# A change to a kernel

A Trainium2 kernel in Tile. Each change is traced through the code before it is run; then its result is given, and at the end why.

## The inputs

From the reference program:

~~~python
D_MODEL = 1024
BATCH = 1
SEQ = 512
DEPTH = 1
GRID_W = 64
N_HEADS = 16
HEAD_DIM = D_MODEL // N_HEADS
ATTN_WIDTH = N_HEADS * HEAD_DIM
WIN_ROWS = 8
WIN_COLS = 16
Q_COLS = 16
K_COLS = 32
N_CBLK = GRID_W // Q_COLS
LRU_WIDTH = D_MODEL
LRU_BLOCKS = 16
LRU_BLOCK = LRU_WIDTH // LRU_BLOCKS
LRU_C = 8.0
CONV_W = 4
CONV_LEFT = 2
D_FF = 2816
FFN_RES = 0.5
EPS = 1e-6
IN_WIDTH = 2 * LRU_WIDTH + 3 * ATTN_WIDTH + 2 * D_MODEL
DEPTH_2 = 2
HEAD_DIM_2 = 64
SC_WIDTH = 512
SC_TAPS = 3
DA_HEADS = 8
DA_WIDTH = DA_HEADS * HEAD_DIM_2
DA_PAIRS = ((128, 1), (512, 4), (2048, 16))
CC_WIDTH = 512
CC_TAPS = 31
SB_HEADS = 8
SB_WIDTH = SB_HEADS * HEAD_DIM_2
BLOCK_Q = 128
FFN_TAPS = 3
REL_BUCKETS = 32
REL_MAX_DIST = 2048
N_EVEN = (DEPTH_2 + 1) // 2
N_ODD = DEPTH_2 // 2
EVEN_IN = 3 * SC_WIDTH + 3 * DA_WIDTH
EVEN_MIX = SC_WIDTH + DA_WIDTH
ODD_IN = 2 * CC_WIDTH + 3 * SB_WIDTH
ODD_MIX = CC_WIDTH + SB_WIDTH
_drawn_inputs = setup_inputs
def setup_inputs(seed=0):
    out = dict(first_inputs(seed))
    for name, value in second_inputs(seed + 1).items():
        if name != "x":
            out[name + "_2"] = value
    return out
def setup_inputs(seed=0):
    import zlib
    import numpy as np
    out = dict(_drawn_inputs(seed))
    spreads = {}
    factors = {'norm_ffn1': 3.245,
     'norm_mix': 3.57,
     'q_norm': 8.0,
     'k_norm': 8.0,
     'rel_pos_bias': 14.614,
     'norm_ffn2': 13.157,
     'b_cc_2': 133.9,
     'ln_cc_b_2': 200.0,
     'b_ffn_conv_2': 123.933,
     'conv_b': 2.892,
     'norm_g_2': 18.804,
     'rel_bias_2': 63.088,
     'ln_cc_g_2': 64.0}
    for name, (base, spread) in spreads.items():
        noise = np.random.default_rng([zlib.crc32(name.encode()), seed]).standard_normal(out[name].shape)
        drawn = base * np.exp(spread * noise) if base else spread * noise
        out[name] = __import__('jax').numpy.asarray(drawn.astype(out[name].dtype))
    for name, factor in factors.items():
        out[name] = (out[name] * factor).astype(out[name].dtype)
    return out
~~~

## The kernel

This version passes the check below. Parts that the changes do not touch are left out, as marked.

~~~python
import math
from contextlib import ExitStack
import numpy as np
import concourse.bass as bass
import concourse.tile as tile
from concourse import mybir
F32 = mybir.dt.float32
F32R = mybir.dt.float32r
AF = mybir.ActivationFunctionType
ALU = mybir.AluOpType
PSUM = bass.MemoryType.PSUM
DRAM = bass.MemoryType.DRAM
P = 128
S = 512
D = 1024
KD = D // P
DFF = 2816
KF = DFF // P
EPS = 1e-6
NEG = -1.0e30
NH = 16
DH = 64
CAUSAL = [(0, n + 1) for n in range(4)]
GELU_C = math.sqrt(2.0 / math.pi)
WARM = 10
HALVES = (slice(0, S // 2), slice(S // 2, S))
WHOLE = slice(0, S)
class Split:
    def __init__(self, raw, lo):
        self.raw, self.lo, self.shape = raw, lo, raw.shape
    def __getitem__(self, i):
        return Split(self.raw[i], self.lo[i])
    def rearrange(self, *a, **kw):
        return Split(self.raw.rearrange(*a, **kw), self.lo.rearrange(*a, **kw))
class Net:
    def __init__(self, ctx, tc, ins):
        self.ctx, self.tc, self.nc, self.ins = ctx, tc, tc.nc, ins
        pool = lambda name, **kw: ctx.enter_context(tc.tile_pool(name=name, **kw))
        self.cp = pool("const", bufs=1)
# ... lines 40 to 56 left out
        self.V = self.cp.tile([P, n], F32, name="vecs")
        nc.sync.dma_start(self.V[:, 0:KD], ins["vecs"][:, 0:KD])
        self.XA = self.xp.tile([P, KD, S], F32, name="x")
        self.X = [self.XA[:, k, :] for k in range(KD)]
        self.ones = self.cp.tile([P, P], F32, name="ones")
        nc.vector.memset(self.ones, 1.0)
        self.epst = self.cp.tile([P, 1], F32, name="epst")
        nc.vector.memset(self.epst, EPS)
        self.ident = self.cp.tile([P, P], F32, name="ident")
# ... lines 66 to 70 left out
    def consts(self):
        self.nc.sync.dma_start(self.V[:, KD:], self.ins["vecs"][:, KD:])
        self.nc.sync.dma_start(self.ident, self.ins["ident"])
        self.spread = self.cp.tile([P, P], F32, name="spread")
        self.nc.vector.tensor_scalar(self.spread, self.ident, -0.5, None, ALU.mult)
    def psum(self, kind="m", bank=None):
        if kind == "o":
            self.turn = 1 - self.turn if bank is None else bank
            return self.ps[kind].tile([P, S], F32, name="pso", tag=f"o{self.turn}", bufs=1)
        return self.ps[kind].tile([P, S], F32, name=f"ps{kind}", tag=kind)
    def vec(self, name, i):
        o, n = VEC_OFF[name]
        return self.V[:, o + i : o + i + 1]
    def tmp(self, name="t", n=S, dt=F32):
        return self.tp.tile([P, n], dt, name=name, tag="t")
    def wload(self, src, alloc=None, cuts=None):
        nc = self.nc
        n = math.prod(src.shape[1:])
        src, second = (src.raw, src.lo) if isinstance(src, Split) else (src, None)
        raw = self.wp.tile([P, 1024], F32, name="raw", tag="raw", bufs=3)
        if cuts is None:
            dst = raw[:, :n]
            if len(src.shape) == 3:
                dst = dst.rearrange("p (m k) -> p m k", m=src.shape[1])
            nc.sync.dma_start(dst, src)
        if alloc is None:
            his = [self.wp.tile([P, 1024], F32R, name="whi", tag="whi", bufs=3)[:, :n]]
            los = [self.wp.tile([P, 1024], F32R, name="wlo", tag="wlo", bufs=3)[:, :n]]
        else:
            his, los = alloc()
        if cuts is not None:
            his, los = ([t[:, a:b] for a, b in zip((0,) + cuts, cuts)] for t in (his[0], los[0]))
        out, c0 = [], 0
        for hi, lo in zip(his, los):
            c = slice(c0, c0 + hi.shape[1])
            if cuts is not None:
                nc.sync.dma_start(raw[:, c], src[:, c])
                self.load_x(HALVES[0], c0 // P, c.stop // P)
            nc.scalar.copy(hi, raw[:, c])
            if second is not None:
                dst = lo
                if len(src.shape) == 3:
                    dst = dst.rearrange("p (m k) -> p m k", m=src.shape[1])
                nc.sync.dma_start(dst.bitcast(F32), second)
            else:
                nc.vector.tensor_tensor(out=lo, in0=raw[:, c], in1=hi.bitcast(F32), op=ALU.subtract)
            out += [(hi[:, f : f + P], lo[:, f : f + P]) for f in range(0, hi.shape[1], P)]
            c0 = c.stop
        return out
    def presplit(self, name):
        nc, src = self.nc, self.ins[name]
        lo = self.dp.tile(list(src.shape), F32, name=name + "_lo")
        self.ins[name] = Split(src, lo)
        for m in range(src.shape[0]):
            raw = self.wp.tile([P, 1024], F32, name="raw", tag="raw", bufs=3)
# ... lines 126 to 133 left out
    def split(self, pool, src, tag, name="sp", bufs=None, eng=None):
        nc = self.nc
        hi = pool.tile([P, S], F32R, name=name + "h", tag=tag, bufs=bufs)
        lo = pool.tile([P, S], F32R, name=name + "l", tag=tag, bufs=bufs)
        nc.scalar.copy(hi, src)
        (eng or nc.vector).tensor_tensor(out=lo, in0=src, in1=hi.bitcast(F32), op=ALU.subtract)
        return hi, lo
    def mm3(self, out, w, x, start, stop):
        nc = self.nc
        nc.tensor.matmul(out, w[0], x[0], start=start, stop=False)
        nc.tensor.matmul(out, w[1], x[0], start=False, stop=False)
        nc.tensor.matmul(out, w[0], x[1], start=False, stop=stop)
    def mmk(self, out, w, acts, ks, c, first, last):
        for k in ks:
            self.mm3(out, w[k - min(ks)], [a[:, c] for a in acts[k]], k == first, k == last)
    def proj(self, src, acts, kind="m", key=None):
        if key in self.ready:
            return self.ready.pop(key)
        ps = self.psum(kind)
        K = len(acts)
        for k0 in range(0, K, 8):
            ks = range(k0, min(K, k0 + 8))
            w = self.wload(src[:, k0 * P : ks.stop * P])
            ks = self.order or ks
            self.mmk(ps, w, acts, ks, WHOLE, ks[0] if self.order else 0, ks[-1] if self.order else K - 1)
        return ps
    def begin(self, tiles, allocs=(), before=lambda c: None, after=lambda: None, first=None):
# ... lines 161 to 178 left out
    def finish(self, src, acts, split, evac, after, pool=None, first=0):
        K = len(acts)
# ... lines 181 to 186 left out
        if pool is not None:
            n1 = (K - first) * P
            alloc = lambda: [[pool.tile([P, n1], F32R, name=nm, tag="w", bufs=2 * split)] for nm in ("oh", "ol")]
# ... lines 190 to 205 left out
    def stat(self, t, c, first, of="x", direct=False):
        nc = self.nc
        if direct:
            sq = self.tp.tile([P, S // 2], F32, name="sq", tag="sq", bufs=2)
            for h in HALVES:
                if c.start <= h.start < c.stop:
                    nc.scalar.activation(sq, t[:, h], AF.Square)
                    self.sums(sq, h, c, of)
            return
        if first and c.start == 0:
            self.acc[of] = self.tp.tile([P, S], F32, name="acc", tag="acc", bufs=1)
        acc = self.acc[of]
        if first:
            nc.scalar.activation(acc[:, c], t[:, c], AF.Square)
        else:
            sq = self.tmp("sq")
            nc.scalar.activation(sq[:, c], t[:, c], AF.Square)
            nc.vector.tensor_tensor(out=acc[:, c], in0=acc[:, c], in1=sq[:, c], op=ALU.add)
    def stat2(self, ts, c):
        nc = self.nc
        sq = [self.tp.tile([P, S // 2], F32, name="sq", tag="sq", bufs=2) for _ in ts]
        for q, t in zip(sq, ts):
            nc.scalar.activation(q, t[:, c], AF.Square)
        nc.vector.tensor_tensor(out=sq[0], in0=sq[0], in1=sq[1], op=ALU.add)
        self.sums(sq[0], c, c, "x")
    def sums(self, sq, h, c, of):
        new = (of, c.start) not in self.st
        if new:
            self.st[of, c.start] = self.psum("t")
        st = self.st[of, c.start]
        for i, b in enumerate(range(h.start // P, h.stop // P)):
            self.nc.tensor.matmul(
                st[:, b : b + 1], sq[:, i * P : (i + 1) * P], self.ones[:, 0:1], start=new and i == 0, stop=True,
                skip_group_check=True)
    def rnorm(self, of, n, R, c):
        nc = self.nc
        if of in self.acc:
            self.sums(self.acc[of][:, c], c, c, of)
            if c.stop == S:
                del self.acc[of]
        st = self.st.pop((of, c.start))
        b0, b1 = c.start // P, c.stop // P
        T = lambda nm: self.tp.tile([P, 4], F32, name=nm, tag="sm", bufs=8)[:, b0:b1]
        v, u, r, y = T("v"), T("u"), T("r"), T("y")
        nc.vector.tensor_scalar(v, st[:, b0:b1], 1.0 / n, EPS, ALU.mult, ALU.add)
        nc.scalar.activation(u, st[:, b0:b1], AF.Sqrt, bias=self.epst, scale=1.0 / n)
        nc.vector.reciprocal(r, u)
        for b in range(b1 - b0):
            i = slice(b, b + 1)
            nc.vector.scalar_tensor_tensor(y[:, i], r[:, i], v[:, i], r[:, i], ALU.mult, ALU.mult)
        nc.vector.scalar_tensor_tensor(r, y, -3.0, r, ALU.add, ALU.mult)
        bc = self.psum("t")
        for b in range(b0, b1):
            nc.tensor.matmul(
                bc[:, b * P : (b + 1) * P], r[:, b - b0 : b - b0 + 1].to_broadcast([P, P]), self.spread,
                start=b == b0, stop=True, skip_group_check=True)
        if R is not None:
            nc.scalar.copy(R[:, c], bc[:, c])
        return bc
    def new_R(self):
        return self.tp.tile([P, S], F32, name="R", tag="R", bufs=2)
    def alloc_h(self):
        self.H = [[self.hp.tile([P, S], F32R, name=n, tag="h") for n in ("hh", "hl")] for _ in range(KD)]
    def h_scaled(self, spec, k, c):
        nc = self.nc
        g = self.vec(spec[1], spec[2] + k)
        hi, lo = self.H[k]
        nc.scalar.activation(hi[:, c], self.X[k][:, c], AF.Copy, scale=g)
        nc.vector.scalar_tensor_tensor(lo[:, c], self.X[k][:, c], g, hi[:, c].bitcast(F32), ALU.mult, ALU.subtract)
    def prep(self, spec, c):
# ... lines 276 to 284 left out
        R = self.rnorm("x", D, None, c)
# ... lines 286 to 294 left out
    def load_x(self, c, k0=0, k1=KD):
        x = self.ins["x"].rearrange("k p s -> p k s")
        for k in range(k0, k1, 4):
            ks = slice(k, min(k1, k + 4))
            self.nc.sync.dma_start(self.XA[:, ks, c], x[:, ks, c])
    def first_prep(self, spec):
        for c in HALVES:
            self.load_x(c)
        self.alloc_h()
        for k in range(KD):
            self.h_scaled(spec, k, WHOLE)
        for k in range(KD):
            self.stat(self.X[k], WHOLE, k == 0)
    def updated(self, nxt, m, c, last=False):
        if nxt[0] == "end":
            return self.nc.sync.dma_start(self.out[m][:, c], self.X[m][:, c])
        if nxt[0] == "scaled":
            if m == 0 and c.start == 0:
                self.alloc_h()
            self.h_scaled(nxt, m, c)
        self.stat(self.X[m], c, m == 0, "x", last)
    def post(self, mix, gname, g0, nxt, c):
        nc = self.nc
        R = self.rnorm("mix", D, None, c)
# ... lines 319 to 335 left out
    def first_begin(self, tiles, allocs):
        spec = PREP["f1"]
        def before(c):
            if c.start:
                self.load_x(c)
                scaled(c)
        def scaled(c):
            for k in range(KD):
                self.h_scaled(spec, k, c)
        def after():
            self.consts()
            for k in range(KD):
                self.stat(self.X[k], WHOLE, k == 0)
            self.prep(spec, WHOLE)
        self.alloc_h()
        self.begin(tiles, allocs, before, after, lambda: scaled(HALVES[0]))
    def ffn(self, up, down, nxt, conv=None, post=None, extra=None):
        nc, tc = self.nc, self.tc
        with tc.tile_pool(name="mida", bufs=KD) as sa, tc.tile_pool(name="mid", bufs=2 * KF - KD) as sp:
            with tc.tile_pool(name="ft", bufs=2) as fp:
                part = lambda nm: [sp.tile([P, S], F32R, name=nm, tag="s") for _ in range(2)]
# ... lines 357 to 363 left out
                R = self.R
                if conv is not None:
                    pads = [fp.tile([P, S + 2], F32, name=f"pad{i}", bufs=1) for i in range(2)]
# ... lines 367 to 370 left out
                for j in range(KF):
                    pg = self.proj(up[2 * j], h, "m", key=(up.tensor.name, 2 * j))
                    pu = self.proj(up[2 * j + 1], h, "o", key=(up.tensor.name, 2 * j + 1))
                    gp = fp.tile([P, S], F32, name="gp", tag="gp")
# ... lines 375 to 385 left out
                    md = fp.tile([P, S], F32, name="md", tag="md")
# ... lines 387 to 392 left out
            with tc.tile_pool(name="fm", bufs=KD) as mp:
                mix = {}
                def evac(m, ps, c, last=False):
                    if post is None:
                        t = self.tmp("dx")
                        nc.vector.scalar_tensor_tensor(t[:, c], ps, 0.5, R[:, c], ALU.mult, ALU.mult)
                        nc.vector.tensor_tensor(out=self.X[m][:, c], in0=self.X[m][:, c], in1=t[:, c], op=ALU.add)
                        self.updated(nxt, m, c, last)
                    else:
                        if m not in mix:
                            mix[m] = mp.tile([P, S], F32, name="mix", tag="mix")
                        nc.vector.tensor_tensor(out=mix[m][:, c], in0=ps, in1=R[:, c], op=ALU.mult)
                        self.stat(mix[m], c, m == 0, "mix", last)
                def after(c):
                    if post is not None:
                        self.post(mix, *post, nxt, c)
                    self.prep(nxt, c)
                self.finish(down, mids, 3 if nxt[0] == "normed" else 2, evac, after)
    def attention(self, ap, Q, K, V, blocks, step, logits, out, mask=None, lag=1, bank=None):
        nc = self.nc
        W, todo = [], [(a, b) for a in range(2) for b in range(4)]
        ps = {}
        for t in range(len(todo) + lag + 1):
# ... lines 416 to 426 left out
            if lag <= t < len(todo) + lag:
# ... lines 428 to 430 left out
                if b == 0:
                    W.append([ap.tile([P, 3 * step + 4, P], F32R, name=f"p{i}", tag=f"p{i}", bufs=2) for i in "hl"])
# ... lines 433 to 438 left out
                nc.scalar.copy(ph, src)
                nc.vector.tensor_tensor(out=pl, in0=src, in1=ph.bitcast(F32), op=ALU.subtract)
            if t in (4 + lag, 8 + lag):
                a = int(t > 4 + lag)
# ... lines 443 to 454 left out
                out(a, o[0:DH], o[DH:P])
            yield
    def values(self, ap, v):
        nc = self.nc
        vt = self.psum("t")
        for b in range(4):
            c = slice(b * P, (b + 1) * P)
            nc.tensor.transpose(vt[:, c], v[:, c], self.ident)
        src = vt.rearrange("p (g a d) -> p g a d", a=2, d=DH)
        V = ap.tile([P, 4, 2, 2, DH], F32R, name="v", tag="v", bufs=2)
        nc.scalar.copy(V[:, :, :, 0], src)
        nc.vector.tensor_tensor(out=V[:, :, :, 1], in0=src, in1=V[:, :, :, 0].bitcast(F32), op=ALU.subtract)
        return V
    @staticmethod
    def some(gen, n):
        for _ in range(n):
            if next(gen, StopIteration) is StopIteration:
                return
            yield
    @staticmethod
    def chain(*gens):
        for g in gens:
            if g is not None:
                yield from g
    @staticmethod
    def weave(*gens):
        live = [[g, n, 0] for g, n in gens if g is not None and n]
        while any(i < n for _, n, i in live):
            e = min((e for e in live if e[2] < e[1]), key=lambda e: (e[2] + 0.5) / e[1])
            next(e[0], None)
            e[2] += 1
        for g, _, _ in live:
            for _ in g:
                pass
    def softmax(self, ap, bias):
        nc = self.nc
        def f(a, b, ps, n):
            l = ap.tile([P, n], F32, name="l", tag="l", bufs=2)
            m = ap.tile([P, 1], F32, name="m", tag="m", bufs=8)
            bb = bias(a, b)
            nc.vector.tensor_tensor_reduce(l, ps[:, :n], bb, -1.0, 3.0e38, ALU.add, ALU.min, m)
            den = ap.tile([P, 1], F32, name="den", tag="m", bufs=8)
            nc.scalar.activation(l, l, AF.Exp, bias=m, scale=-1.0, accum_out=den)
            rd = ap.tile([P, 1], F32, name="rd", tag="m", bufs=8)
            nc.vector.reciprocal(rd, den)
            nc.vector.tensor_scalar(l, l, rd, None, ALU.mult)
            return l
        return f
    def stack_q(self, ap, q, bufs):
        nc = self.nc
        Q = []
        for a in range(2):
            z, y = slice(a * DH, (a + 1) * DH), slice((1 - a) * DH, (2 - a) * DH)
            t = ap.tile([P, S], F32R, name="qs", tag="q", bufs=bufs)
            nc.scalar.activation(t[z], q[z], AF.Copy, scale=0.125)
            nc.vector.scalar_tensor_tensor(t[y], q[z], 0.125, t[z].bitcast(F32), ALU.mult, ALU.subtract)
            Q.append(t)
        return Q
    def stack_k(self, ap, k, bufs, copy):
        nc = self.nc
        K = []
        for a in range(2):
            z, y = slice(a * DH, (a + 1) * DH), slice((1 - a) * DH, (2 - a) * DH)
            kh = ap.tile([P, S], F32R, name="kh", tag="k", bufs=bufs)
            kl = ap.tile([P, S], F32R, name="kl", tag="k", bufs=bufs)
            nc.scalar.copy(kh[z], k[z])
            nc.vector.tensor_tensor(out=kl[z], in0=k[z], in1=kh[z].bitcast(F32), op=ALU.subtract)
            nc.scalar.copy(kh[y], kh[z])
            copy(kl[y], kl[z])
            K.append((kh, kl))
        return K
    def softplus_neg(self, pool, lam, n):
        nc = self.nc
        T = lambda nm: pool.tile([P, n], F32, name=nm)
# ... lines 529 to 547 left out
    def lru_conv(self, lp, pad, ps, m):
        nc = self.nc
        nc.scalar.copy(pad[:, 2 : S + 2], ps)
        xc = lp.tile([P, S], F32, name="xc", tag="xc", bufs=1)
        w = lambda t: self.vec("conv_w", t * KD + m)
        nc.scalar.activation(xc, pad[:, 0:S], AF.Identity, bias=self.vec("conv_b", m), scale=w(0))
        for t in range(1, 4):
            nc.vector.scalar_tensor_tensor(xc, pad[:, t : t + S], w(t), xc, ALU.mult, ALU.add)
        return xc, self.split(lp, xc, "xs", "xs", 2)
    def lru_gates(self, lp, d, m, xc, xs, gw, p2, m4, hb, th):
        nc = self.nc
        pr = []
        for g in range(2):
            ps = self.psum("m")
            self.mm3(ps, gw[2 * d + g], xs, True, True)
            t = th if g == 0 else lp.tile([P, S], F32, name="wx", tag="wx", bufs=2)
            bi = (2 * d + g) * KD + m
            nc.scalar.activation(t, ps, AF.Tanh, bias=hb[:, bi : bi + 1], scale=0.5)
            pr.append(t)
        i = d * KD + m
        wx = pr[1]
        e1 = lp.tile([P, S], F32, name="e1", tag="e1", bufs=1)
# ... lines 570 to 572 left out
        nq = lp.tile([P, S], F32, name="nq", tag="nq", bufs=2)
# ... lines 574 to 579 left out
    def lru_scan(self, yp, st):
        nc = self.nc
        for th, a, wx in st:
            nc.vector.scalar_tensor_tensor(wx, wx, -0.25, th, ALU.mult, ALU.mult)
        (_, a0, w0), (_, a1, w1) = st
        hs = yp.tile([P, S], F32, name="hs", tag="hs", bufs=KD)
        nc.vector.tensor_tensor_scan(w0, a0, w0, 0.0, ALU.mult, ALU.add)
        nc.vector.tensor_tensor_scan(w1[:, ::-1], a1[:, ::-1], w1[:, ::-1], 0.0, ALU.mult, ALU.add)
        nc.vector.tensor_tensor(out=hs, in0=w0, in1=w1, op=ALU.add)
        return hs
    def gelu_times(self, hs, ps):
        nc = self.nc
        gr = self.tmp("gr")
        nc.scalar.copy(gr, ps)
        t = self.tmp("g2")
        nc.scalar.activation(t, gr, AF.Square)
        nc.vector.tensor_scalar(t, t, 0.044715, 1.0, ALU.mult, ALU.add)
        nc.vector.tensor_tensor(out=t, in0=t, in1=gr, op=ALU.mult)
        nc.scalar.activation(t, t, AF.Tanh, scale=GELU_C)
        nc.vector.scalar_tensor_tensor(t, t, 1.0, gr, ALU.add, ALU.mult)
        nc.vector.tensor_tensor(out=hs, in0=t, in1=hs, op=ALU.mult)
    def sigm2(self, ps):
        s = self.tmp("sg")
        self.nc.scalar.activation(s, ps, AF.Tanh, scale=0.5)
        return s
    def mixer1(self, nxt):
        nc, tc, ins = self.nc, self.tc, self.ins
        w_in = ins["w_in"]
        with ExitStack() as ctx:
            pool = lambda name, bufs: ctx.enter_context(tc.tile_pool(name=name, bufs=bufs))
            c1, yp = pool("m1c", 1), pool("m1y", KD)
            inner = ctx.enter_context(ExitStack())
            lp, ap = (inner.enter_context(tc.tile_pool(name=n, bufs=2)) for n in ("m1l", "m1a"))
            h = self.H
# ... lines 614 to 616 left out
            part = lambda i: [flat(ap.tile([P, 10, P], F32R, name="b" + i, tag="p" + i, bufs=2))]
            self.begin(
                [(("q", 0), w_in[2 * KD]), (("k", 0), w_in[3 * KD]), (("xr", 0), w_in[0]), (("v", 0), w_in[6 * KD])],
                [lambda: (part("h"), part("l"))])
            lo, ln = VEC_OFF["lam"]
            p2, m4 = self.softplus_neg(c1, self.V[:, lo : lo + ln], ln)
            bo, bn = VEC_OFF["b_gates"]
            hb = c1.tile([P, bn], F32, name="hb")
            nc.vector.tensor_scalar(hb, self.V[:, bo : bo + bn], 0.5, None, ALU.mult)
            heads = c1.tile([P, 2], F32, name="heads")
            nc.sync.dma_start(heads, ins["heads"])
            t = self.wp.tile([P, 1024], F32, name="raw", tag="raw", bufs=3)
            nc.sync.dma_start(t[0:48], ins["sel"])
            sel = c1.tile([48, 1024], F32R, name="sel")
            nc.scalar.copy(sel, t[0:48])
            sp = c1.tile([48, P], F32R, name="ssp")
            nc.vector.memset(t[0:48, 0:P], 0.0)
            nc.scalar.copy(sp, t[0:48, 0:P])
            pad = c1.tile([P, S + 3], F32, name="xp")
            nc.gpsimd.memset(pad[:, 0:2], 0.0)
            nc.gpsimd.memset(pad[:, S + 2 : S + 3], 0.0)
            NR = 16
            roots = c1.tile([P, 2 * S + NR], F32, name="roots")
# ... lines 640 to 643 left out
            HS, YA, QK, VV = {}, {}, {}, {}
            def unit(m):
                if m < KD:
                    raws, sqs = [], []
                    def sums(w):
                        for b in range(4):
                            o = 8 * w + 2 * b
                            nc.tensor.matmul(
                                st[:, o : o + 2], sqs[w][:, b * P : (b + 1) * P], heads, start=o == 0, stop=True,
                                skip_group_check=True)
                    for w in range(2):
                        ps = self.proj(w_in[(2 + w) * KD + m], h, key=("qk"[w], m))
                        raw = ap.tile([P, S], F32, name="qr", tag="qr", bufs=3)
                        nc.scalar.copy(line(raw), grid(ps))
                        sq = self.tmp("sq")
                        nc.scalar.activation(sq, raw, AF.Square)
                        raws.append(raw)
                        sqs.append(sq)
                        if w == 0:
                            yield
                            st = self.psum("t")
                        else:
                            sums(0)
                            yield
                    ps = self.proj(w_in[m], h, key=("xr", m))
                    sums(1)
                    nc.vector.tensor_scalar(ss, st[:, 0:NR], 1.0 / DH, EPS, ALU.mult, ALU.add)
                    xc, xs = self.lru_conv(lp, pad, ps, m)
                    gw = self.wload(ins["lru_w"][m])
                    yield
                    ps = self.proj(w_in[6 * KD + m], h, key=("v", m))
                    v = ap.tile([P, S], F32, name="v", tag="qr", bufs=3)
                    nc.scalar.copy(line(v), grid(ps))
                    yield
                    sts = [self.lru_gates(lp, d, m, xc, xs, gw, p2, m4, hb, ths[d]) for d in range(2)]
                    VV[m] = self.values(ap, v)
                    if m == 0:
                        self.ready["ga"] = self.proj(w_in[4 * KD], h, "o")
                    nc.scalar.activation(roots, roots, AF.Sqrt)
                    rs = c1.tile([P, NR], F32, name="rs", tag="rs", bufs=2)
# ... lines 684 to 687 left out
                    nc.vector.tensor_tensor(
                        out=sp[32 : 32 + NR], in0=rt[0:NR, 0:P], in1=sp[0:NR].bitcast(F32), op=ALU.subtract)
                    HS[m] = self.lru_scan(yp, sts)
                    yield
                if 0 <= m - 1 < KD:
                    self.gelu_times(HS[m - 1], self.proj(w_in[KD + m - 1], h, key="gr"))
                    yield
                    s = self.sigm2(self.proj(w_in[4 * KD + m - 1], h, key="ga"))
                    nc.vector.scalar_tensor_tensor(HS[m - 1], s, 1.0, HS[m - 1], ALU.add, ALU.mult)
                    yield
                if m >= 2:
                    merge(m - 2, self.sigm2(self.proj(w_in[5 * KD + m - 2], h)))
                    yield
                if m < KD:
                    for w in range(2):
# ... lines 703 to 711 left out
            def attend(m):
                bts = []
                for a in range(2):
                    bt = ap.tile([P, 896], F32, name="bt", tag="bt", bufs=2)
                    nc.sync.dma_start(bt, ins["rpb"][2 * m + a])
                    bts.append(bt)
                def bias(a, n):
                    return bts[a][:, off[n] : off[n] + P * (rng[n][1] - rng[n][0])]
                ya = yp.tile([P, S], F32, name="ya", tag="ya", bufs=2)
                YA[m] = ya
                def put(a, o, p):
                    z = slice(a * DH, (a + 1) * DH)
                    nc.scalar.copy(grid(ya)[z], line(o))
                    nc.vector.tensor_tensor(out=grid(ya)[z], in0=line(p), in1=grid(ya)[z], op=ALU.add)
                return self.attention(ap, *QK.pop(m), VV.pop(m), rng, 2, self.softmax(ap, bias), put)
            def merge(i, s):
                nc.vector.scalar_tensor_tensor(YA[i], s, 1.0, YA[i], ALU.add, ALU.mult)
                nc.vector.scalar_tensor_tensor(HS[i], HS[i], 0.5, YA[i], ALU.mult, ALU.add)
            for m in range(KD + 1):
                n = 4 * (m < KD) + 2 * (m > 0) + (m > 1)
                self.weave((unit(m), n), (attend(m - 1) if m > 0 else None, 10))
            merge(KD - 1, self.sigm2(self.proj(w_in[6 * KD - 1], h)))
            inner.close()
            op = pool("m1o", 2 * KD)
            Y = [self.split(op, HS[m], "y", "y") for m in range(KD)]
            def evac(m, ps, c, last=False):
                nc.vector.scalar_tensor_tensor(self.X[m][:, c], ps, 0.5, self.X[m][:, c], ALU.mult, ALU.add)
                self.updated(nxt, m, c, last)
            self.finish(ins["w_out"], Y, 0, evac, lambda c: self.prep(nxt, c))
    def even(self, nxt):
        nc, tc, ins = self.nc, self.tc, self.ins
        with ExitStack() as ctx:
            pool = lambda name, bufs: ctx.enter_context(tc.tile_pool(name=name, bufs=bufs))
            yp, early = pool("ey", 8), pool("eye", 8)
            inner = ctx.enter_context(ExitStack())
            bp, c1, ap, lp = (inner.enter_context(tc.tile_pool(name=n, bufs=1)) for n in ("eb", "ec", "ea", "el"))
            NB = 640
            scr = self.dp.tile([8, NB], F32, name="scr")
            ta, tb = (ap.tile([P, 1024], F32, name="vb", tag="v", bufs=2) for _ in range(2))
# ... lines 751 to 761 left out
            part = lambda i: [flat(bp.tile([P, 13, P], F32R, name="b" + i, tag="p" + i, bufs=2))]
            self.begin(
                [(("q", 0), w_in[12]), (("k", 0), w_in[16]), (("v", 0), w_in[20]), (("c", 0), w_in[4]), (("x", 0), w_in[8])],
                [lambda: (part("h"), part("l"))] * 2)
            pads = [c1.tile([P, S + 2], F32, name=f"pe{i}") for i in range(2)]
            for t in pads:
                nc.gpsimd.memset(t[:, 0:2], 0.0)
            Y, QK, VV = {}, {}, {}
            def unit(m):
                q = self.stack_q(ap, self.proj(w_in[12 + m], h, key=("q", m)), 4)
                yield
                QK[m] = q, self.stack_k(ap, self.proj(w_in[16 + m], h, key=("k", m)), 8, nc.scalar.copy)
                yield
                ps = self.proj(w_in[20 + m], h, key=("v", m))
                v = self.tmp("v")
                nc.scalar.copy(v, ps)
                VV[m] = self.values(ap, v)
                yield
            def gated(ms):
                for m in ms:
                    pc = self.proj(w_in[4 + m], h, key=("c", m))
                    gc = lp.tile([P, S], F32, name="gc", tag="gc", bufs=1)
                    nc.scalar.copy(gc, pc)
                    yield
                    px = self.proj(w_in[8 + m], h, key=("x", m))
                    pad = pads[m % 2]
                    nc.vector.tensor_tensor(out=pad[:, 2:], in0=px, in1=gc, op=ALU.mult)
                    t = yp.tile([P, S], F32, name="cv", tag="y")
                    w = lambda i: self.vec("w_sc", i * 4 + m)
                    nc.scalar.activation(t, pad[:, 2:], AF.Copy, scale=w(2))
                    nc.vector.scalar_tensor_tensor(t, pad[:, 1 : S + 1], w(1), t, ALU.mult, ALU.add)
                    nc.vector.scalar_tensor_tensor(t, pad[:, 0:S], w(0), t, ALU.mult, ALU.add)
                    yield
                    pb = self.proj(w_in[m], h)
                    nc.vector.tensor_tensor(out=t, in0=pb, in1=t, op=ALU.mult)
                    Y[m] = t
                    yield
            def attend(m):
                bts = []
                for a in range(2):
                    bt = ap.tile([P, S], F32, name="bt", tag="bt", bufs=2)
                    base = scr[2 * m + a : 2 * m + a + 1, :]
                    nc.sync.dma_start(bt, bass.AP(tensor=base.tensor, offset=base.offset, ap=[[1, P], [1, S]]))
                    bts.append(bt)
                yb = yp.tile([P, S], F32, name="yb", tag="y")
                Y[4 + m] = yb
                def put(a, o, p):
                    z = slice(a * DH, (a + 1) * DH)
                    nc.scalar.copy(yb[z], o)
                    nc.vector.tensor_tensor(out=yb[z], in0=p, in1=yb[z], op=ALU.add)
                bias = lambda a, n: bts[a][:, 0 : P * (n + 1)][:, ::-1]
                return self.attention(bp, *QK.pop(m), VV.pop(m), CAUSAL, 3, self.softmax(ap, bias), put)
            extra = gated(range(4))
            YS = {}
            for m in range(5):
                if m > 1:
                    for k in list(Y):
                        if len(YS) < 4 and k not in YS and k < 4 + m - 1:
                            YS[k] = self.split(early, Y[k], "y", "y", eng=nc.vector)
                take = (2, 2, 2, 2, 4)[m]
                steps = self.chain(unit(m) if m < 4 else None, self.some(extra, take))
                self.weave((steps, 3 * (m < 4) + take), (attend(m - 1) if m > 0 else None, 10))
            inner.close()
            op = pool("eo", 2 * KD - 8)
            YS.update({k: self.split(op, Y[k], "y", "y") for k in range(KD) if k not in YS})
            self.order = list(YS)
            self.out_proj(yp, ins["w_out_even"], YS, 4, KD, nxt, pool("ew", 1))
            self.order = None
    def out_proj(self, yp, w, Y, split, g0, nxt, wpool, part=None, k0=0):
        nc = self.nc
        mix = {}
        def evac(m, ps, c, last=False):
            if m not in mix:
                mix[m] = yp.tile([P, S], F32, name="mix", tag="y")
            if part is None:
                nc.scalar.copy(mix[m][:, c], ps)
            else:
                nc.vector.tensor_tensor(out=mix[m][:, c], in0=ps, in1=part[m][:, c], op=ALU.add)
            self.stat(mix[m], c, m == 0, "mix", last)
        def after(c):
            self.post(mix, "norm_g", g0, nxt, c)
            self.prep(nxt, c)
        self.finish(w, Y, split, evac, after, wpool, k0)
    def odd(self, nxt):
        nc, tc, ins = self.nc, self.tc, self.ins
        with ExitStack() as ctx:
            pool = lambda name, bufs: ctx.enter_context(tc.tile_pool(name=name, bufs=bufs))
            yp, cp, kp = pool("oy", 8), pool("oyc", KD), pool("ok", 1)
            inner = ctx.enter_context(ExitStack())
            bp, c1, ap = (inner.enter_context(tc.tile_pool(name=n, bufs=1)) for n in ("ob", "oc", "oa"))
            h, w_in, w_out = self.H, ins["w_in_odd"], ins["w_out_odd"]
            flat = lambda t: t.rearrange("p k q -> p (k q)")[:, :1024]
            part = lambda i: [flat(bp.tile([P, 13, P], F32R, name="b" + i, tag="p" + i, bufs=2))]
            self.begin(
                [(("gate", 0), w_in[4]), (("a", 0), w_in[0]), (("q", 0), w_in[8]), (("k", 0), w_in[12]), (("v", 0), w_in[16])],
                [lambda: (part("h"), part("l"))] * 2)
            T = 31
            cm = self.tmp("cm")
            nc.sync.dma_start(cm[:, 0:P], ins["cmask"])
            mask = [c1.tile([P, P], F32R, name=f"mask{i}") for i in range(2)]
            for t, u in zip(mask, (self.ident, cm[:, 0:P])):
                nc.scalar.copy(t, u)
            zero = c1.tile([P, 1], F32, name="zero")
            nc.gpsimd.memset(zero, 0.0)
            pads = [c1.tile([P, S + T - 1], F32, name=f"po{i}") for i in range(2)]
            for t in pads:
                nc.gpsimd.memset(t[:, 0 : T - 1], 0.0)
            def stick(a, n, ps, w):
                f = ap.tile([P, S + 1], F32, name="f", tag="f", bufs=3)
                s = ps[:, :w]
                nc.gpsimd.memset(f[:, w : w + 1], 1.0)
                nc.scalar.activation(f[:, :w], s, AF.Sigmoid, scale=-1.0)
                nc.scalar.activation(s, s, AF.Sigmoid)
                r = f[:, :w][:, ::-1]
                nc.vector.tensor_tensor_scan(r, r, zero.to_broadcast([P, w]), 1.0, ALU.mult, ALU.add)
                nc.vector.tensor_tensor(out=f[:, :w], in0=s, in1=f[:, 1 : w + 1], op=ALU.mult)
                return f
            C, YD, QK, VV = {}, {}, {}, {}
            def unit(m):
                qk = self.stack_q(kp, self.proj(w_in[8 + m], h, key=("q", m)), 4)
                yield
                QK[m] = qk, self.stack_k(kp, self.proj(w_in[12 + m], h, key=("k", m)), 8, nc.scalar.copy)
                yield
                ps = self.proj(w_in[16 + m], h, key=("v", m))
                v = self.tmp("v")
                nc.scalar.copy(v, ps)
                VV[m] = self.values(ap, v)
                yield
            def gated(m):
                pg = self.proj(w_in[4 + m], h, key=("gate", m))
                C[m] = yp.tile([P, S], F32, name="cv", tag="y")
                nc.scalar.activation(C[m], pg, AF.Sigmoid)
                yield
                pa = self.proj(w_in[m], h, key=("a", m))
                nc.vector.tensor_tensor(out=pads[m % 2][:, T - 1 :], in0=pa, in1=C[m], op=ALU.mult)
                yield
            NT = 3
            def conv(m):
                t, pad = self.psum("o", 1), pads[m % 2]
                w = lambda i: self.vec("w_cc", i * 4 + m)
                nc.scalar.activation(C[m], pad[:, T - 1 :], AF.Identity, bias=self.vec("b_cc", m), scale=w(T - 1))
                for step in range(6):
                    for i in range(T - 1):
                        if i * 6 // (T - 1) != step:
                            continue
                        if (i + 1) * NT // (T - 1) > i * NT // (T - 1):
                            u = ap.tile([P, S], F32, name="tap", tag="tap", bufs=1)
                            nc.scalar.activation(u, pad[:, i : i + S], AF.Copy, scale=w(i))
                            nc.gpsimd.tensor_tensor(out=C[m], in0=C[m], in1=u, op=ALU.add)
                        elif i == 0:
                            nc.vector.tensor_scalar(t, pad[:, 0:S], w(0), None, ALU.mult)
                        else:
                            nc.vector.scalar_tensor_tensor(t, pad[:, i : i + S], w(i), t, ALU.mult, ALU.add)
                    if step == 5:
                        nc.vector.tensor_tensor(out=C[m], in0=t, in1=C[m], op=ALU.add)
                    yield
            def norm():
                yield
                yield
                mu = self.psum("t")
                for m in range(4):
                    nc.tensor.matmul(mu, self.ones, C[m], start=m == 0, stop=m == 3)
                yield
                mus = self.tmp("mus")
                nc.scalar.activation(mus, mu, AF.Copy, scale=1.0 / 512)
                for m in range(4):
                    nc.gpsimd.tensor_tensor(out=C[m], in0=C[m], in1=mus, op=ALU.subtract)
                    self.stat(C[m], WHOLE, m == 0, "ln")
                    yield
            def scaled():
                R = self.rnorm("ln", 512, None, WHOLE)
                for m in range(4):
                    nc.vector.scalar_tensor_tensor(C[m], C[m], self.vec("ln_g", m), R, ALU.mult, ALU.mult)
                    nc.scalar.activation(C[m], C[m], AF.Silu, bias=self.vec("ln_b", m))
                    YC.append(self.split(kp if m < 2 else op, C[m], "q" if m < 2 else "y", "y", 4))
            def outs():
                for k in range(3):
                    YS.append(self.split(cp, YD[k], "y", "y"))
                    yield
                for m in range(0, KD, 2):
                    w = self.wload(w_out[m : m + 2, :, : 3 * P].rearrange("m p k -> p m k"))
                    for i in range(2):
                        ps = self.psum("m")
                        self.mmk(ps, w[3 * i :], YS, range(3), WHOLE, 0, 2)
                        PART.append(kp.tile([P, S], F32, name="part", tag="k", bufs=8))
                        nc.scalar.copy(PART[-1], ps)
                        yield
            YC, YS, PART = [], [], []
            def attend(m):
                yb = yp.tile([P, S], F32, name="yd", tag="y")
                YD[m] = yb
                def put(a, o, p):
                    z = slice(a * DH, (a + 1) * DH)
                    u = self.tmp("yp")
                    nc.scalar.copy(u[z], p)
                    nc.scalar.copy(yb[z], o)
                    nc.gpsimd.tensor_tensor(out=yb[z], in0=yb[z], in1=u[z], op=ALU.add)
                return self.attention(bp, *QK.pop(m), VV.pop(m), CAUSAL, 3, stick, put, mask, 2, 0)
            for g in (gated(0), unit(0)):
                for _ in g:
                    pass
            convs = self.chain(*(conv(m) for m in range(4)))
            self.weave((self.chain(gated(1), unit(1)), 5), (attend(0), 11), (self.some(convs, 8), 8))
            self.weave((self.chain(gated(2), unit(2), gated(3)), 7), (attend(1), 11), (self.some(convs, 8), 8))
            self.weave((unit(3), 3), (attend(2), 11), (convs, 8))
            self.weave((attend(3), 11), (norm(), 8), (outs(), 11))
            inner.close()
            op, wpool = pool("oo", 1), pool("ow", 1)
            YS.append(self.split(cp, YD[3], "y", "y"))
            N = 3
            w = [self.wload(w_out[m][:, 3 * P :]) for m in range(N)]
            ps = [self.psum(kind) for kind in "mmo"]
            for m in range(N):
                self.mmk(ps[m], w[m], YS, range(3, 4), WHOLE, 3, None)
            scaled()
            acts = YS + YC
            for m in range(N):
                self.mmk(ps[m], w[m][1:], acts, range(4, KD), WHOLE, None, KD - 1)
                self.ready["out", m] = ps[m]
            self.out_proj(yp, w_out, acts, KD - N, 5 * KD, nxt, wpool, PART, 3)
STAGES = ("f1", "m1", "f2", "e", "f3", "o", "f4")
PREP = {
    "f1": ("scaled", "norm_ffn1", 0),
    "m1": ("normed", "norm_mix", 0),
    "f2": ("scaled", "norm_ffn2", 0),
    "e": ("normed", "norm_g", 0),
    "f3": ("scaled", "norm_g", 2 * KD),
    "o": ("normed", "norm_g", 4 * KD),
    "f4": ("scaled", "norm_g", 6 * KD),
}
def build(tc, ins, out, stages=STAGES):
    with ExitStack() as ctx:
        n = Net(ctx, tc, ins)
        n.out = out
        n.early = stages[0] != "f1"
# ... lines 997 to 1020 left out
VEC_OFF = {}
def _cols(v):
    v = np.asarray(v, np.float32)
    return v.reshape(-1, P).T
def _mk(w):
    w = np.asarray(w)
    K, M = w.shape[0] // P, w.shape[1] // P
    return np.ascontiguousarray(w.reshape(K, P, M, P).transpose(2, 1, 0, 3).reshape(M, P, K * P))
def _mk2(w):
    a = _mk(w)
    n = a.shape[0] // 2
    return np.ascontiguousarray(np.stack([a[:n], a[n:]], 1).reshape(a.shape))
def _bucket_tables():
    d = np.arange(640) - 127
    dd = np.maximum(d, 1).astype(np.float32)
    large = 16 + (np.log(dd / np.float32(16)) / np.float32(math.log(128)) * np.float32(16)).astype(np.int32)
    b = np.where(d < 16, d, np.minimum(large, 31))
    b = np.maximum(b, 0)
    onehot = (b[None, :] == np.arange(32)[:, None]).astype(np.float32)
    cnt = (d <= 128).astype(int) + (d % 4 == 0) + (d % 16 == 0)
    cnt = np.where(d >= 0, cnt, 0)
    lnc = np.where(cnt > 0, np.log(np.maximum(cnt, 1)), NEG).astype(np.float32)
    return onehot, np.ascontiguousarray(np.broadcast_to(lnc, (8, 640)))
def _rpb(r):
    r = np.asarray(r)
    full = np.full((16, 15, 96), NEG, np.float32)
    full[:, :, 33:64] = r
    inner = np.full((16, 15, 96), NEG, np.float32)
    inner[:, :, 40:56] = r[:, :, 7:23]
    out = np.empty((16, 8, 16, 896), np.float32)
    for i in range(16):
        a = 48 - 16 - i
        mid = inner[:, :, a : a + 48]
        own = np.full((16, 15, 16), NEG, np.float32)
        own[:] = full[:, :, 48 - i : 64 - i]
# ... lines 1056 to 1070 left out
def layout(x, norm_ffn1, w_ffn1_gu, w_ffn1_down, norm_mix, w_in, conv_w, conv_b, lru_w_gates, lru_b_gates,
# ... lines 1072 to 1074 left out
    A = np.asarray
# ... lines 1076 to 1078 left out
    tile2 = lambda v: np.tile(A(v).reshape(-1), 2)[:, None]
# ... lines 1080 to 1122 left out
def kernel(**inputs):
# ... lines 1124 to 1127 left out
    ins = {
        n: nc.dram_tensor(n, v.shape, mybir.dt.from_np(v.dtype), kind="ExternalInput").ap() for n, v in arrays.items()
    }
    out = nc.dram_tensor("out_0", (KD, P, S), F32, kind="ExternalOutput").ap()
# ... lines 1132 to 1136 left out
~~~

## The check

Each version is built for the chip and then run in the instruction-level simulator with its race detector on. The run must end, and the outputs must be finite and agree with the reference within bounds. A version can fail by a data race, a semaphore race, a deadlock, NaN or inf, wrong values, a read of memory that it has not written, or a refusal by the build. The simulator fills memory that was never written with NaN and refuses most reads of bytes that still belong to an earlier tile. Tile gives a tile its slot at its first write; tiles of one tag take their slots in the order in which the code first writes them, while other ready work may be reordered; a deadlock over slots is found when the kernel is built.

## Change 1, to the kernel above

~~~diff
--- before.py
+++ after.py
@@ -928,12 +928,19 @@
                     nc.gpsimd.tensor_tensor(out=C[m], in0=C[m], in1=mus, op=ALU.subtract)
                     self.stat(C[m], WHOLE, m == 0, "ln")
                     yield
-            def scaled():
                 R = self.rnorm("ln", 512, None, WHOLE)
                 for m in range(4):
                     nc.vector.scalar_tensor_tensor(C[m], C[m], self.vec("ln_g", m), R, ALU.mult, ALU.mult)
+                for m in range(4):
                     nc.scalar.activation(C[m], C[m], AF.Silu, bias=self.vec("ln_b", m))
-                    YC.append(self.split(kp if m < 2 else op, C[m], "q" if m < 2 else "y", "y", 4))
+                yield
+                for m in range(4):
+                    hi = kp.tile([P, S], F32R, name="yh", tag="q", bufs=4)
+                    lo = C[m].bitcast(F32R)
+                    nc.scalar.copy(hi, C[m])
+                    nc.vector.tensor_tensor(out=lo, in0=C[m], in1=hi.bitcast(F32), op=ALU.subtract)
+                    YC.append((hi, lo))
+                    yield
             def outs():
                 for k in range(3):
                     YS.append(self.split(cp, YD[k], "y", "y"))
@@ -964,16 +971,15 @@
             self.weave((self.chain(gated(1), unit(1)), 5), (attend(0), 11), (self.some(convs, 8), 8))
             self.weave((self.chain(gated(2), unit(2), gated(3)), 7), (attend(1), 11), (self.some(convs, 8), 8))
             self.weave((unit(3), 3), (attend(2), 11), (convs, 8))
-            self.weave((attend(3), 11), (norm(), 8), (outs(), 11))
+            self.weave((attend(3), 11), (norm(), 13), (outs(), 11))
             inner.close()
-            op, wpool = pool("oo", 1), pool("ow", 1)
+            wpool = pool("ow", 1)
             YS.append(self.split(cp, YD[3], "y", "y"))
             N = 3
             w = [self.wload(w_out[m][:, 3 * P :]) for m in range(N)]
             ps = [self.psum(kind) for kind in "mmo"]
             for m in range(N):
                 self.mmk(ps[m], w[m], YS, range(3, 4), WHOLE, 3, None)
-            scaled()
             acts = YS + YC
             for m in range(N):
                 self.mmk(ps[m], w[m][1:], acts, range(4, KD), WHOLE, None, KD - 1)
~~~

### Trace

1. The hunks in order.
 - `def scaled():` is removed. Its `rnorm("ln", ...)` and the scale by `ln_g` move to the end of `norm()`. They use PSUM kind "t", the "sm" tiles and `acc`.
 - The four Silu activations get a loop of their own, then a `yield`.
 - The split of `C[m]` is rewritten. The high part is a `kp` tile, tag "q", bufs 4, for all four m. The low part is `C[m].bitcast(F32R)`, which is the "y" slot of pool `yp` itself.
 - The `norm()` weight goes from 8 to 13.
 - Pool `op` ("oo") goes, and `wpool` stays.
 - The `scaled()` call between the two `mmk` loops goes.

2. Generator count. `norm()` yields twice, once after `mu`, four times in the subtract loop, once after Silu and four times in the split loop, which makes 12 yields. Thirteen calls of `next` run it to its end, and `weave` drains any rest. `YC` has four entries before `acts = YS + YC`. `YS` gets 0..2 from `outs` and 3 after the weave, so indices 0..7 stay right. This closes.

3. Does the moved `rnorm` read something not yet ready? Its key "ln" is put into `self.acc` by `stat(C[m], WHOLE, m == 0, "ln")` for m = 0..3, all before it in the same generator. `sums` fills columns 0..3 of `st`. `bc` is then read by the four VectorE scalings as `R`, one PSUM operand beside one SBUF operand, which is legal. `acc` is deleted at `c.stop == S`. `psum("t")` is now taken twice while `attend(3)` is alive. Whether attention takes "t" banks lies in left-out lines. `st` is freed by its two reads and `bc` by four VectorE ops that need no step of attention, so the printed lines show no cycle. This closes as far as they reach.

4. Do the high parts collide with live Q tiles? `stack_q` allocates two "q" tiles per m with bufs 4, so at the start of the last weave the slots hold m = 2 and m = 3. `attend(2)` ran in the weave before, so two slots come free for yh 0 and yh 1. yh 2 is written in step index 10 of 13, at key 10.5/13 = 0.81. Attention has `todo` of 8 entries and lag 2, hence 11 steps. If the logits are read for t < 8, the last read of Q is at 7.5/11 = 0.68, before it. Nothing in attention waits for `YC` either, so yh 2 and 3 can simply wait. The logits lines are left out, but no dependency from Q's readers back to yh exists in the printed code. This closes.

5. Is the in-place split sound? `nc.scalar.copy(hi, C[m])` reads C, then `tensor_tensor(out=lo, in0=C[m], in1=hi.bitcast(F32))` writes C. Tile orders the copy before the overwrite through its access history. Both views cover the same [128, 512] 4-byte elements. The Trainium skill's VectorE page says `tensor_tensor` has no 2-port mode, so each element is read at its own position before its write. All operands are in SBUF. The output AP is F32R, which the matmul takes. The values are the same differences as before.

6. Who holds the "y" slots now? `yp = pool("oy", 8)`, and tag "y" carries `cv` (C[0..3]) and `yd` (YD[0..3]), which makes 8 tiles in 8 slots. `out_proj` is called with this `yp` and does `mix[m] = yp.tile([P, S], F32, name="mix", tag="y")` for m = 0..7, eight more tiles. Before the change, the last reader of each C[m] was its split, and the last reader of each YD[k] was its split into `cp`, so all 8 slots were free before the mixes. Now `lo` is C[m], and its readers are the matmuls `mm3(..., w[0], x[1], ...)` for every output column block.

7. Hand run. YD[0..3] are released after their splits, which gives four slots to mix[0], mix[1], mix[2] and mix[3]. mix[0..2] come from `ready["out", m]`, and mix[3] from the first projection in `finish`. mix[4] needs a C slot. Each C slot is released only after all its accessors, including the projections of outputs 5, 6 and 7, which the code issues after evac 4.

8. Can those projections finish without mix[4]? Their results stay in PSUM until `evac` writes `mix[m]`, and mix[4], [5], [6] and [7] all need C slots. No C slot is free until output 7 has been accumulated over its whole width. `finish` has split = KD - N = 5, weights kept with `bufs=2 * split`, and `evac(m, ps, c)` and `after(c)` taking a half c. This indicates that outputs 3..7 are done for one half and then for the other, though the loop is left out. By half, the unevacuated tiles would be outputs 4..7 for half 0 and outputs 4..7 for half 1, that is 8 PSUM tiles. PSUM has 8 banks. Kind "o" alone takes two of them and "t" at least one, and the "mix" statistics `st` also hold a bank of "t" from the first `sums` until `rnorm`. So kinds "m" and "o" cannot supply 8.

9. Could one bank serve both halves of an output? Then four tiles would be needed for outputs 4..7. The size of pool "m" is left out, so this case is not excluded by arithmetic. `finish` would still have to place every half 1 matmul before any evacuation of outputs 4..7. Where the second half follows `after(HALVES[0])`, new projections take fresh slots, and these wait on evacuation. The ring then is: evac 4 waits for a C slot, C waits for the matmuls of output 7, and those wait for a PSUM slot that evac 4 must free. No second copy of `lo` exists to break it.

10. Other places. Dropping `op` frees SBUF. `wpool` is opened after `inner.close()` as before. `PART` uses tag "k", with 8 slots held by K tiles, and is unchanged. The two `mmk` loops keep start at k = 3 and stop at k = 7.

11. Weighing. The arithmetic, the "q" slots and the moved norm close. The fault is the lifetime of `C[m]` in tag "y": twelve tiles (C[0..3] and mix[0..7]) are wanted over 8 slots while C stays live to the last projection. This should show as a slot deadlock at build. The left-out `finish` loop and the size of pool "m" leave some doubt.

Verdict before the run: it deadlocks (chance of passing: 7 in 100).

### Result

The version deadlocked.

~~~text
DeadlockException: Deadlock detected!
Tile mix_18233 (needed by I-18234, InstTensorTensor from kernel.py::839) is waiting for a slot of tag 'y' of pool 'oy' (bufs=8); all of that tag's slots are held by cv_16515, cv_16595, cv_16987, cv_17331, mix_18152, mix_18156, mix_18161, mix_18212.
Tile raw_18998 (needed by I-18999, InstDMACopy from kernel.py::95) is waiting for a slot of tag 'raw' (without tag= or offset=, a tile's tag is its name) of pool 'wts' (bufs=3); all of that tag's slots are held by raw_18633, raw_18643, raw_18653.
Tile pso_18410 (needed by I-18411, InstMatmult from kernel.py::143) is waiting for a slot of tag 'o0' of pool 'pso' (bufs=1); all of that tag's slots are held by pso_18217.
Tile psm_18430 (needed by I-18431, InstMatmult from kernel.py::143) is waiting for a slot of tag 'm' of pool 'pmm' (bufs=2); all of that tag's slots are held by psm_18238, psm_18280.
Tile pso_18450 (needed by I-18451, InstMatmult from kernel.py::143) is waiting for a slot of tag 'o1' of pool 'pso' (bufs=1); all of that tag's slots are held by pso_18259.
If the tiles on a line above must be live at the same time, raise bufs= for their tag or give some of them another tag.
  line 1138, in kernel: with tile.TileContext(nc) as tc:
~~~

## Trying a fix

Steps 6 and 7 found this fault. `mix_18233` is mix[4]; the listed holders in `oy` are the four `cv` tiles, now low parts, and mix[0..3]. The other lines wait downstream. The repair must supply four slots outside `yp`; `wpool` opens after `inner.close()`, where `oo` held four tiles.

~~~diff
--- before.py
+++ after.py
@@ -833,5 +833,6 @@
         def evac(m, ps, c, last=False):
             if m not in mix:
-                mix[m] = yp.tile([P, S], F32, name="mix", tag="y")
+                mp, nb = (yp, None) if part is None or m < 4 else (wpool, 4)
+                mix[m] = mp.tile([P, S], F32, name="mix", tag="y", bufs=nb)
             if part is None:
                 nc.scalar.copy(mix[m][:, c], ps)
~~~

In `odd`, mix[0..3] take the slots that `YD` leaves and mix[4..7] take four slots of `wpool`, so no evacuation waits for `C`. The four new tiles need 8 KiB per partition, as much as the removed `oo` pool held, so space should be unchanged. `even` passes no `part` and keeps its slots. The in-place low parts and early norm have not yet been run in the simulator; their ordering closes on the printed lines, which leaves a small risk. Chance of passing: 90 in 100.

The patched version was refused by the build.

~~~text
DOES NOT COMPILE: [INTERNAL_ERROR] [NCC_INLA001] Unhandled exception with message: === BIR verification failed ===
Reason: Instruction output is consumed by FP32r matmult I-18118 but is not rounded to FP32r
Instruction: I-16516
Opcode: Activation
Instruction Source: (Activation: I-16516)Source Kernel "kernel:"File "kernel.py",line 894
Output index: 0
Argument AP:
Access Pattern: [[512,128],[1,512]]
Offset: 0
Memory Location: {cv_16515}@SB<0,120704>(128x2048)#Internal DebugInfo: <cv_16515||[128, 512]>
[cut]
~~~

### A second try, on top of the first

The run shows that the slot deadlock is gone and that it hid a second fault, which the first patch kept. The build says that an FP32r matmul, I-18118, consumes the output of Activation I-16516, and names the location `cv_16515`. That tile is `C[0]`: an F32 tile, first written by the Sigmoid of `gated` as plain F32. Change 1 set this off with `lo = C[m].bitcast(F32R)`, which makes the whole tile an operand of `mm3`. The last write through the F32R view does not help, because the verifier also holds the earlier F32 writer of that location to the rule. The tail of the message is cut. The low part needs an F32R tile of its own, for all four m. Tag "y" has room: the splits in `outs` release YD[0..2], and C[0] is released by its own subtract. No other printed line views an F32 tile as F32R.

~~~diff
--- before.py
+++ after.py
@@ -938,5 +938,5 @@
                 for m in range(4):
                     hi = kp.tile([P, S], F32R, name="yh", tag="q", bufs=4)
-                    lo = C[m].bitcast(F32R)
+                    lo = yp.tile([P, S], F32R, name="yl", tag="y")
                     nc.scalar.copy(hi, C[m])
                     nc.vector.tensor_tensor(out=lo, in0=C[m], in1=hi.bitcast(F32), op=ALU.subtract)
~~~

Every writer of a low part now writes an F32R tile, so the verifier's complaint should go. Low parts 0..2 take the slots of YD[0..2] and low part 3 that of C[0]. By code order YD[3] is first written before them, at 6.5/11 against 8.5/13. Four slots then remain for mix[0..3], with mix[4..7] in `wpool`, and the space total is unchanged. The risk left is a fault in the simulator, which no version has yet reached. Chance of passing: 90 in 100.

The patched version passed the check.

The run confirms the pair of patches. The first alone was refused by the build, the second alone was not run, and neither ran on a chip. They cure both faults; the low parts no longer lie in `C[m]`, and `wpool` takes back the 8 KiB saved. "must supply four slots outside `yp`" is too strong: a larger `bufs` of `yp` could supply them, space allowing. "which no version has yet reached" is wrong: the starting kernel passed the simulator. "The other lines wait downstream" partly guesses at the `finish` loop.

## Why change 1 failed

By the check's text a tile takes its slot at its first write, and by the message it waits while live tiles hold every slot of its tag. Before the change, the splits were the last readers of C and of YD, so all eight slots were free for the mixes. With the low parts inside C, four slots stayed held until the last projection, and mix[4] found none free.

The runs showed a second fault, which the deadlock hid. By the build's refusal, the output of an Activation that an FP32r matmul consumes has to be rounded to FP32r. The refusal does not reach every F32 write: `wload` fills low parts with a DMA through `dst.bitcast(F32)`, and that kernel passes. The F32R view made the C tile such an operand, though `gated` writes it first as plain F32. `split` protected these lines before: it gave both parts tiles declared F32R and wrote them as such.

The low parts now have F32R tiles in four "y" slots, which leaves four for mix[0..3]. By this count the four slots in `wpool` are still needed.

On a chip. The build stops while the instructions are being ordered, so no program exists and nothing reaches a chip.

The trace in hindsight. The forecast was right, by the real cause. Steps 6 and 7 decided it, and they hold.

Step 5 closed too soon. Its order of read and write stands, but "The output AP is F32R, which the matmul takes" looked at the last write alone, and the build refused the tile for an earlier F32 write. Mending the slots alone therefore did not make the version pass.

Steps 8 and 9 rested on the left-out `finish` loop and the size of pool "m". The message settles the size: `pmm` has bufs=2, so "m" and "o" together give four tiles, and all four are held. Three more PSUM tiles wait behind them, which supports the ring of step 9; that these belong to the second half remains likely. Steps 3 and 4 leaned on left-out attention lines; the message names no "t" or "q" tile, and the patched version, which keeps both, passed.

To carry over. When a change makes a long-lived matmul operand a view of a tile instead of a tile of its own, list every later allocation of that tile's tag up to the operand's last reader, and check that nothing which those readers wait for, here the PSUM evacuations, needs a slot that the operand holds when no other is free. For an F32R view that a matmul reads, check also every earlier writer of the tile, not only the last: the build refused an F32 output of a compute instruction there.
